# A change to a kernel

A Trainium2 kernel in Tile for eight cores. Each change is traced through the code before it is run; then its result is given, and at the end why.

## The inputs

From the reference program:

~~~python
D_MODEL = 1024
BATCH = 1
SEQ = 512
DEPTH = 1
N_META = 16
N_ATTN_HEADS = 16
QK_NOPE_DIM = 64
QK_ROPE_DIM = 32
QK_HEAD_DIM = QK_NOPE_DIM + QK_ROPE_DIM
V_HEAD_DIM = 64
Q_LORA_RANK = 384
KV_LORA_RANK = 256
ROPE_THETA = 10000.0
ATTN_WIDTH = N_ATTN_HEADS * V_HEAD_DIM
Q_BLOCK = 128
SSD_EXPAND = 2
SSD_WIDTH = SSD_EXPAND * D_MODEL
SSD_HEAD_DIM = 64
N_SSD_HEADS = SSD_WIDTH // SSD_HEAD_DIM
N_SSD_GROUPS = 4
D_STATE = 128
CONV_WIDTH = 5
CONV_DIM = SSD_WIDTH + 2 * N_SSD_GROUPS * D_STATE
CHUNK = 128
N_BRANCHES = 2
NORM_EPS = 1e-6
IN_SPLITS = (Q_LORA_RANK, KV_LORA_RANK, QK_ROPE_DIM, ATTN_WIDTH, SSD_WIDTH, CONV_DIM, 2 * N_SSD_HEADS, N_BRANCHES * D_MODEL)
IN_DIM = Q_LORA_RANK + KV_LORA_RANK + QK_ROPE_DIM + ATTN_WIDTH + SSD_WIDTH + CONV_DIM + 2 * N_SSD_HEADS + N_BRANCHES * D_MODEL
kernel_name = "hybrid_mla_ssd_meta_encoder"
_drawn_inputs = setup_float32
def setup_float32(seed: int = 0) -> dict:
    key = jax.random.key(0)
    ks = jax.random.split(key, 20)
    f32 = jnp.float32
    nrm = lambda k, shape, s: jax.random.normal(k, shape, f32) * s
    gain = lambda k, shape: 1.0 + 0.02 * jax.random.normal(k, shape, f32)
    u = jax.random.uniform(ks[10], (DEPTH, 2, N_SSD_HEADS), f32)
    dt0 = jnp.exp(u * (math.log(0.1) - math.log(0.001)) + math.log(0.001))
    dt_bias = dt0 + jnp.log(-jnp.expm1(-dt0))
    a_log = jnp.log(jax.random.uniform(ks[11], (DEPTH, 2, N_SSD_HEADS), f32, 1.0, 16.0))
    return {
        "x": jax.random.normal(ks[0], (BATCH, SEQ, D_MODEL), f32),
        "meta_tokens": nrm(ks[1], (N_META, D_MODEL), 1.0),
        "norm_w": gain(ks[2], (DEPTH, D_MODEL)),
        "w_in": nrm(ks[3], (DEPTH, D_MODEL, IN_DIM), D_MODEL ** -0.5),
        "q_norm_w": gain(ks[4], (DEPTH, Q_LORA_RANK)),
        "w_uq": nrm(ks[5], (DEPTH, Q_LORA_RANK, N_ATTN_HEADS * QK_HEAD_DIM), Q_LORA_RANK ** -0.5),
        "kv_norm_w": gain(ks[6], (DEPTH, KV_LORA_RANK)),
        "w_ukv": nrm(ks[7], (DEPTH, KV_LORA_RANK, N_ATTN_HEADS * (QK_NOPE_DIM + V_HEAD_DIM)), KV_LORA_RANK ** -0.5),
        "w_attn_proj": nrm(ks[8], (DEPTH, ATTN_WIDTH, D_MODEL), ATTN_WIDTH ** -0.5),
        "conv_w": nrm(ks[9], (DEPTH, CONV_WIDTH, CONV_DIM), CONV_WIDTH ** -0.5),
        "conv_b": nrm(ks[12], (DEPTH, CONV_DIM), 0.02),
        "dt_bias": dt_bias,
        "a_log": a_log,
        "d_skip": 1.0 + 0.1 * jax.random.normal(ks[13], (DEPTH, N_SSD_HEADS), f32),
        "ssd_norm_w": gain(ks[14], (DEPTH, SSD_WIDTH)),
        "w_ssd_proj": nrm(ks[15], (DEPTH, SSD_WIDTH, D_MODEL), SSD_WIDTH ** -0.5),
        "w_out": nrm(ks[16], (DEPTH, D_MODEL, D_MODEL), D_MODEL ** -0.5),
        "final_norm_w": gain(ks[17], (D_MODEL,)),
    }
def setup_float32(seed=0):
    import zlib
    import numpy as np
    out = dict(_drawn_inputs(seed))
    spreads = {}
    factors = {'meta_tokens': 3.518,
     'norm_w': 3.812,
     'q_norm_w': 8.0,
     'kv_norm_w': 8.0,
     'conv_b': 30.056,
     'ssd_norm_w': 46.888,
     'final_norm_w': 8.258,
     'd_skip': 8.0}
    for name, (base, spread) in spreads.items():
        noise = np.random.default_rng([zlib.crc32(name.encode()), seed]).standard_normal(out[name].shape)
        drawn = base * np.exp(spread * noise) if base else spread * noise
        out[name] = __import__('jax').numpy.asarray(drawn.astype(out[name].dtype))
    for name, factor in factors.items():
        out[name] = (out[name] * factor).astype(out[name].dtype)
    return out
def setup_inputs():
    return {k: jnp.asarray(v).astype(jnp.bfloat16) for k, v in setup_float32(0).items()}
~~~

## The kernel

This version passes the check below.

~~~python
from contextlib import ExitStack
import numpy as np
import ml_dtypes
from concourse import mybir
import concourse.bass as bass
BF = mybir.dt.bfloat16
F32 = mybir.dt.float32
AF = mybir.ActivationFunctionType
OP = mybir.AluOpType
AX = mybir.AxisListType
ALL = ("core_a", "core_b", "hbm")
GROUPS = [list(range(8))]
EPS = 1e-6
def input_shard_spec():
    return {
        "x": (None, ALL, None),
        "w_uq": (None, None, ALL),
        "w_ukv": (None, None, ALL),
        "a_log": (None, None, ALL),
        "d_skip": (None, ALL),
        "ssd_norm_w": (None, ALL),
    }
def _tables():
    i = np.arange(128)
    ident = np.eye(128)
    t1f = (i[:, None] > i[None, :]) * 1.0
    t2f = (i[:, None] <= i[None, :]) * 1.0
    t1b = (i[:, None] < i[None, :]) * 1.0
    t2b = (i[:, None] >= i[None, :]) * 1.0
    sq = np.stack([ident, t1f, t2f, t1b, t2b], 1).astype(ml_dtypes.bfloat16)
    pair = ((i[:, None] % 64) == (i[None, :] % 64)).astype(np.float32)
    inv = (10000.0 ** (-np.arange(0, 32, 2, dtype=np.float32) / 32)).astype(np.float32)
    ang = np.arange(528, dtype=np.float32)[:, None] * inv[None, :]
    cos, sin = np.cos(ang), np.sin(ang)
    cc = np.concatenate([cos, cos], 1)
    ss = np.concatenate([-sin, sin], 1)
    cq = np.concatenate([cc[16:].T, cc[16:].T], 0)
    sq2 = np.concatenate([ss[16:].T, ss[16:].T], 0)
    ropeq = np.stack([cq, sq2], 1).astype(ml_dtypes.bfloat16)
    rows = np.concatenate([np.concatenate([16 + 64 * r + np.arange(64), np.arange(16)]) for r in range(8)])
    ropek = np.concatenate([cc[rows], ss[rows]], 1).astype(np.float32)
    sel = np.eye(64).reshape(64, 2, 32).astype(ml_dtypes.bfloat16)
    return sq, pair, ropeq, ropek, sel
def kernel(tc, ins, outs):
    nc = tc.nc
    x, meta, w_in = ins["x"][0], ins["meta_tokens"], ins["w_in"][0]
    out = outs[0][0]
    sq_np, pair_np, ropeq_np, ropek_np, sel_np = _tables()
    sq_d = nc.inline_tensor(sq_np, name="tri_tables")
    pair_d = nc.inline_tensor(pair_np, name="pair_table")
    ropeq_d = nc.inline_tensor(ropeq_np, name="ropeq_table")
    ropek_d = nc.inline_tensor(ropek_np, name="ropek_table")
    sel_d = nc.inline_tensor(sel_np, name="sel_table")
    wv = w_in.rearrange("(k p) c -> p k c", p=128)
    with tc.sbuf_pool(name="sb", bufs=1) as sb, tc.sbuf_pool(name="work", bufs=3) as wk, \
            tc.psum_pool(name="ps", bufs=8) as pp, tc.manual_schedule(), ExitStack() as stack:
        n = [0]
        def st(shape, dt=BF, name=None):
            n[0] += 1
            return sb.tile(shape, dt, name=name or f"t{n[0]}")
        def bank(name="bank"):
            return pp.tile([128, 512], F32, name=name, tag="bank")
        dma = nc.sync.dma_start
        V, S, P, T = nc.vector, nc.scalar, nc.gpsimd, nc.tensor
        def dep(a, b, kind="NoSync"):
            tc.add_manual_dep(a.ins, b.ins.name, mybir.DependencyInfo(
                getattr(mybir.DependencyClass, kind), mybir.DependencyReason.DATA), reason="order")
        xo = st([80, 1024], name="xo")
        ones = st([128, 128], name="ones")
        V.memset(ones[:], 1.0)
        st4 = st([128, 16], F32, name="st4")
        S.preload_act_table_set("natural_log_exp_and_others")
        sd = nc.scalar.dma_start
        tri = st([128, 5, 128], name="tri")
        ident = tri[:, 0, :]
        T1 = [tri[:, 1, :], tri[:, 3, :]]
        T2 = [tri[:, 2, :], tri[:, 4, :]]
        rowsv = st([8, 128], name="rowsv")
        rows2 = st([2, 128], name="rows2")
        alog = st([128, 2, 4], name="alog")
        dtb = st([80, 64], name="dtb")
        dma(out=xo[0:64, :], in_=x)
        sd(out=xo[64:80, :], in_=meta[:, :])
        dma(out=tri[:], in_=sq_d[:])
        sd(out=rowsv[:], in_=ins["norm_w"][0].rearrange("(a b) -> a b", b=128))
        wl = sb.tile([128, 8, 736], BF, name="wl", tag="wl")
        dma(out=wl[:, :, 0:288], in_=wv[:, :, 384:672])
        sd(out=alog[:], in_=ins["a_log"][0].unsqueeze(0).broadcast_to([128, 2, 4]))
        sd(out=dtb[:], in_=ins["dt_bias"][0].rearrange("a b -> (a b)").unsqueeze(0).broadcast_to([80, 64]))
        dma(out=wl[:, :, 288:352], in_=wv[:, :, 6816:6880])
        pid = nc.sync.partition_id()
        grp = pid // 2
        wBC = sb.tile([128, 8, 2, 128], BF, name="wBC", tag="t1")
        wX = sb.tile([128, 8, 256], BF, name="wX", tag="t3")
        wZ = sb.tile([128, 8, 384], BF, name="wZ", tag="t5")
        wM = sb.tile([128, 8, 256], BF, name="wM", tag="t4")
        ropek = st([80, 64], F32, name="ropek")
        nrw = st([80, 640], name="nrw")
        dma(out=wX[:], in_=wv[:, :, bass.ds(pid * 256 + 3744, 256)])
        dma(out=ropek[:], in_=ropek_d[bass.ds(pid * 80, 80), :])
        dma(out=nrw[:, 384:640], in_=ins["kv_norm_w"][0:1, :].broadcast_to([80, 256]))
        dsk = st([128, 4], name="dsk")
        sel = st([64, 2, 4], name="sel")
        cwr = st([6, 512], name="cwr")
        cw = ins["conv_w"][0]
        cb = ins["conv_b"]
        wuq = st([128, 3, 2, 96], name="wuq")
        wukv = st([128, 2, 2, 128], name="wukv")
        ropeq = st([64, 2, 512], name="ropeq")
        wA = st([128, 8, 1024], name="wA")
        wS = st([128, 16, 1024], name="wS")
        wO = st([128, 8, 1024], name="wO")
        wAv = ins["w_attn_proj"][0].rearrange("(k p) c -> p k c", p=128)
        wSv = ins["w_ssd_proj"][0].rearrange("(k p) c -> p k c", p=128)
        wOv = ins["w_out"][0].rearrange("(k p) c -> p k c", p=128)
        xres = st([128, 512], name="xres")
        fw = st([128, 512], name="fw")
        pair = st([128, 128], F32, name="pair")
        def more_loads(gate_on):
            first = dma(out=wl[:, :, 352:736], in_=wv[:, :, 0:384])
            dep(first, gate_on, "Sync")
            dma(out=nrw[:, 0:384], in_=ins["q_norm_w"][0:1, :].broadcast_to([80, 384]))
            dma(out=wZ[:, :, 0:256], in_=wv[:, :, bass.ds(pid * 256 + 1696, 256)])
            dma(out=wZ[:, :, 256:384], in_=wv[:, :, bass.ds(pid * 128 + 672, 128)])
            dma(out=sel[:], in_=sel_d[:, :, bass.ds(pid * 4, 4)])
            dma(out=dsk[:], in_=ins["d_skip"][0:1, :].broadcast_to([128, 4]))
            dma(out=cwr[1:6, 0:256], in_=cw[:, bass.ds(pid * 256, 256)])
            dma(out=cwr[1:6, 256:512].rearrange("t (b c) -> t b c", b=2),
                in_=cw[:, 2048:3072].rearrange("t (b c) -> t b c", b=2)[:, :, bass.ds(grp * 128, 128)])
            dma(out=cwr[0:1, 0:256], in_=cb[0:1, bass.ds(pid * 256, 256)])
            dma(out=cwr[0:1, 256:512].rearrange("t (b c) -> t b c", b=2),
                in_=cb[0:1, 2048:3072].rearrange("t (b c) -> t b c", b=2)[:, :, bass.ds(grp * 128, 128)])
            dma(out=rows2[:], in_=ins["ssd_norm_w"][0].rearrange("(a b) -> a b", b=128))
            dma(out=wuq[:], in_=ins["w_uq"][0].rearrange("(k p) (h c) -> p k h c", p=128, h=2))
            dma(out=wukv[:], in_=ins["w_ukv"][0].rearrange("(k p) (h c) -> p k h c", p=128, h=2))
            dma(out=ropeq[:], in_=ropeq_d[:])
        def proj_loads(gate_on):
            first = dma(out=wBC[:, :, 0, :], in_=wv[:, :, bass.ds(grp * 128 + 5792, 128)])
            dep(first, gate_on, "Sync")
            dma(out=wBC[:, :, 1, :], in_=wv[:, :, bass.ds(grp * 128 + 6304, 128)])
            dma(out=wM[:], in_=wv[:, :, bass.ds(pid * 256 + 6880, 256)])
        def late_loads():
            for h in range(2):
                dma(out=xres[64 * h:64 * h + 64, :], in_=x[:, 512 * h:512 * h + 512])
                dma(out=fw[64 * h:64 * h + 64, :],
                    in_=ins["final_norm_w"][512 * h:512 * h + 512].unsqueeze(0).broadcast_to([64, 512]))
            dma(out=pair[:], in_=pair_d[:])
            late = []
            for dst, src, n_ in ((wS, wSv, 16), (wA, wAv, 8), (wO, wOv, 8)):
                for k in range(n_):
                    dd = dma(out=dst[:, k, :], in_=src[:, k, :])
                    if len(late) >= 3:
                        dep(dd, late[-3], "Sync")
                    late.append(dd)
        wd = st([128, 512], name="wd")
        V.memset(wd[:], 0.0)
        mhalf = st([128, 4], F32, name="mhalf")
        P.memset(mhalf[:], -0.5)
        epst = st([128, 4], F32, name="epst")
        P.memset(epst[:], EPS)
        inv512 = st([1, 1], name="inv512")
        P.memset(inv512[:], 1.0 / 512)
        def warm(cnt, cols=512):
            if not cnt:
                return
            b = bank("warm_ps")
            for _ in range(cnt):
                T.matmul(b[:, 0:cols], lhsT=ones[:], rhs=wd[:, 0:cols], start=True, stop=True)
        def rstd(dst, src, act=False):
            r_, n_ = dst.shape[0], dst.shape[1]
            if act:
                S.activation(dst, src, AF.Ln, bias=epst[0:r_, 0:1])
                S.activation(dst, dst, AF.Exp, scale=-0.5)
                return
            else:
                P.tensor_tensor(out=dst, in0=src, in1=epst[0:r_, 0:n_], op=OP.add)
            P.tensor_tensor(out=dst, in0=dst, in1=mhalf[0:r_, 0:n_], op=OP.pow)
        def hv(ap):
            return ap.rearrange("p (h q) -> p h q", h=4)
        def bc(ap, m=128):
            return ap.unsqueeze(2).broadcast_to([m, 4, 64])
        uT = st([128, 8, 528], name="uT")
        latT = st([128, 6, 8, 64], name="latT")
        grx = st([128, 8, 2, 64], name="grx")
        yrx = st([128, 8, 3, 64], name="yrx")
        orx = st([128, 8, 64], name="orx")
        cc = stack.enter_context(tc.collective(
            replica_groups=GROUPS, shared_outs=[uT[:], latT[:], grx[:], orx[:], yrx[:]], sems=6))
        slots = list(cc.sems)
        def send(dst, src, pat_kind, pat):
            sem = slots.pop(0)
            inc = cc.remote_dma_broadcast_einops(dst, src, remote_sem=sem, **{pat_kind: pat})
            cc.wait_inc(sem, inc, acquire=[dst])
        sqs = wk.tile([128, 1024], BF, name="sqs", bufs=1)
        S.activation(sqs[0:80, :], xo[:], AF.Square, scale=1.0 / 32, accum_out=st4[0:80, 0:1])
        rstd(st4[0:80, 1:2], st4[0:80, 0:1], True)
        ea = st([128, 2, 4], F32, name="ea")
        S.activation(ea[:], alog[:], AF.Exp)
        S.preload_act_table_set("softplus")
        warm(9)
        rows_ps = bank("rows_ps")
        T.matmul(rows_ps[:, 0:8], lhsT=rowsv[:], rhs=ident[0:8, 0:8], start=True, stop=True)
        vec = st([128, 8], F32, name="vec")
        V.tensor_copy(out=vec[:], in_=rows_ps[:, 0:8])
        dg = st([80, 80], name="dg")
        V.tensor_scalar(out=dg[:], in0=ident[0:80, 0:80], scalar1=st4[0:80, 1:2], scalar2=None, op0=OP.mult)
        uo = st([128, 8, 80], name="uo")
        for half in range(2):
            b = bank("ut_ps")
            bv = b[:, 0:320].rearrange("p (k t) -> p k t", k=4)
            for k in range(4):
                T.matmul(bv[:, k, :], lhsT=xo[:, (4 * half + k) * 128:(4 * half + k + 1) * 128], rhs=dg[:], start=True, stop=True)
            uo_ev = V.tensor_tensor(out=uo[:, 4 * half:4 * half + 4, :], in0=bv,
                            in1=vec[:, 4 * half:4 * half + 4].unsqueeze(2).broadcast_to([128, 4, 80]), op=OP.mult)
            send(uT[:, 4 * half:4 * half + 4, 16:528].rearrange("p k (r t) -> p k r t", r=8),
                 uo[:, 4 * half:4 * half + 4, 0:64], "repeat", "R p k t -> S p k R t")
        more_loads(uo_ev)
        def ux(k):
            return uT[:, k, 16:528]
        def lx(k, c=None):
            v = latT[:, k].rearrange("p r f -> p (r f)")
            return v if c is None else v[:, 128 * c:128 * c + 128]
        pad = {}
        for nm in ("x0", "x1", "B", "C"):
            pt = st([128, 532], name="pad" + nm)
            pad[nm] = pt
            P.memset(pt[:, 0:2], 0.0)
            P.memset(pt[:, 530:532], 0.0)
        qT = st([128, 2, 512], name="qT")
        kT = st([128, 2, 528], name="kT")
        Va = st([128, 5, 2, 64], name="Va")
        lo = st([128, 6, 80], name="lo")
        dt = st([128, 2, 5, 4], F32, name="dt")
        P.memset(kT[96:97], 1.0)
        P.memset(lo[:, 5, :], 0.0)
        P.memset(dt[:], 0.0)
        P.tensor_copy(out=uT[:, :, 0:16], in_=uo[:, :, 64:80])
        def in_proj(*pairs, act=False):
            bb = [(pad[nm], w, bank("in_ps"), bank("in_ps")) for nm, w in pairs]
            for kh in range(2):
                for pt, w, b, m in bb:
                    for k in range(4 * kh, 4 * kh + 4):
                        T.matmul(b[:, 0:264], lhsT=w[:, k, :], rhs=uT[:, k, 0:264], start=(k == 0), stop=(k == 7))
                        T.matmul(m[:, 0:264], lhsT=w[:, k, :], rhs=uT[:, k, 264:528], start=(k == 0), stop=(k == 7))
            for pt, w, b, m in bb:
                for o_, i_ in ((pt[:, 2:266], b[:, 0:264]), (pt[:, 266:530], m[:, 0:264])):
                    if act:
                        S.activation(o_, i_, AF.Copy)
                    else:
                        V.tensor_copy(out=o_, in_=i_)
        kps = bank("kv_ps")
        for k in range(8):
            T.matmul(kps[0:80, 0:352], lhsT=uo[:, k, :], rhs=wl[:, k, 0:352], start=(k == 0), stop=(k == 7))
        lat = st([80, 640], name="lat")
        kr1 = st([80, 32], F32, name="kr1")
        kr2 = st([80, 32], F32, name="kr2")
        kpe = st([80, 32], name="kpe")
        dtr = st([80, 64], F32, name="dtr")
        dtl = st([80, 64], name="dtl")
        V.tensor_tensor(out=dtr[:], in0=kps[0:80, 288:352], in1=dtb[:], op=OP.add)
        S.activation(sqs[0:80, 0:256], kps[0:80, 0:256], AF.Square, scale=1.0 / 16, accum_out=st4[0:80, 4:5])
        S.activation(dtl[:], dtr[:], AF.Softplus)
        S.preload_act_table_set("silu_and_others")
        V.tensor_tensor(out=kr1[:], in0=kps[0:80, 256:288], in1=ropek[:, 0:32], op=OP.mult)
        V.tensor_tensor(out=kr2[:, 0:16], in0=kps[0:80, 272:288], in1=ropek[:, 32:48], op=OP.mult)
        V.tensor_tensor(out=kr2[:, 16:32], in0=kps[0:80, 256:272], in1=ropek[:, 48:64], op=OP.mult)
        V.tensor_tensor(out=kpe[:], in0=kr1[:], in1=kr2[:], op=OP.add)
        rstd(st4[0:80, 5:6], st4[0:80, 4:5])
        V.scalar_tensor_tensor(out=lat[:, 384:640], in0=kps[0:80, 0:256], scalar=st4[0:80, 5:6], in1=nrw[:, 384:640], op0=OP.mult, op1=OP.mult)
        warm(6)
        in_proj(("x0", wX[:, :, 0:128]), ("x1", wX[:, :, 128:256]))
        lps = bank("lat_ps")
        lv = lps[:, 0:480].rearrange("p (a t) -> p a t", a=6)
        T.matmul(lv[0:64, 5, :], lhsT=dtl[:], rhs=ident[0:80, 0:80], start=True, stop=True)
        T.matmul(lv[64:96, 5, :], lhsT=kpe[:], rhs=ident[0:80, 0:80], start=True, stop=True)
        for a in (3, 4):
            T.matmul(lv[:, a, :], lhsT=lat[:, a * 128:(a + 1) * 128], rhs=ident[0:80, 0:80], start=True, stop=True)
        V.tensor_copy(out=lo[0:96, 5, :], in_=lv[0:96, 5, :])
        V.tensor_copy(out=lo[:, 3:5, :], in_=lv[:, 3:5, :])
        qps = bank("q_ps")
        for k in range(8):
            T.matmul(qps[0:80, 0:384], lhsT=uo[:, k, :], rhs=wl[:, k, 352:736], start=(k == 0), stop=(k == 7))
        S.activation(sqs[0:80, 0:384], qps[0:80, 0:384], AF.Square, scale=384.0 ** -0.5, accum_out=st4[0:80, 2:3])
        rstd(st4[0:80, 3:4], st4[0:80, 2:3])
        V.scalar_tensor_tensor(out=lat[:, 0:384], in0=qps[0:80, 0:384], scalar=st4[0:80, 3:4], in1=nrw[:, 0:384], op0=OP.mult, op1=OP.mult)
        diag = sb.tile([128, 20, 128], BF, name="diag", tag="t6")
        cvec = st([128, 26], F32, name="cvec")
        def mk_diag(j, E=None):
            for k in range(5):
                if E is None:
                    V.tensor_scalar(out=diag[:, 5 * j + k, :], in0=ident, scalar1=cvec[:, 6 * j + k + 1:6 * j + k + 2], scalar2=None, op0=OP.mult)
                else:
                    E.tensor_scalar(out=diag[:, 5 * j + k, :], in0=ident, scalar1=cvec[:, 6 * j + k + 1:6 * j + k + 2], scalar2=0.0, op0=OP.mult, op1=OP.add)
        zf = st([128, 3, 512], name="zf")
        def zproj(j):
            b = bank("z_ps")
            for k in range(8):
                T.matmul(b[:], lhsT=wZ[:, k, j * 128:(j + 1) * 128], rhs=ux(k), start=(k == 0), stop=(k == 7))
            S.activation(zf[:, j, :], b[:], AF.Silu)
        zproj(0)
        lps = bank("lat_ps")
        lv = lps[:, 0:240].rearrange("p (a t) -> p a t", a=3)
        for a in range(3):
            T.matmul(lv[:, a, :], lhsT=lat[:, a * 128:(a + 1) * 128], rhs=ident[0:80, 0:80], start=True, stop=True)
        lo_ev = V.tensor_copy(out=lo[:, 0:3, :], in_=lv)
        send(latT[:], lo[:, :, 0:64], "repeat", "R p k t -> S p k R t")
        proj_loads(lo_ev)
        late_loads()
        zproj(1)
        cv_ps = bank("cvv_ps")
        for j in range(4):
            T.matmul(cv_ps[:, j * 6:j * 6 + 6], lhsT=cwr[:, j * 128:j * 128 + 128], rhs=ident[0:6, 0:6], start=True, stop=True)
        T.matmul(cv_ps[:, 24:26], lhsT=rows2[:], rhs=ident[0:2, 0:2], start=True, stop=True)
        V.tensor_copy(out=cvec[:], in_=cv_ps[:, 0:26])
        zproj(2)
        dp = bank("dt_ps")
        selv = sel[:].rearrange("p d h -> p (d h)")
        for c in range(4):
            T.matmul(dp[:, c * 8:c * 8 + 8], lhsT=latT[0:64, 5, 2 * c:2 * c + 2, :].rearrange("p r f -> p (r f)"), rhs=selv, start=True, stop=True)
        T.matmul(dp[0:16, 32:40], lhsT=lo[0:64, 5, 64:80], rhs=selv, start=True, stop=True)
        V.tensor_copy(out=dt[:, :, 1:5, :], in_=dp[:, 0:32].rearrange("p (c d h) -> p d c h", c=4, d=2))
        V.tensor_copy(out=dt[0:16, :, 0, :], in_=dp[0:16, 32:40].rearrange("p (d h) -> p d h", d=2))
        wpe = st([128, 3, 4, 32], name="wpe")
        wnp = st([128, 3, 2, 64], name="wnp")
        wkn = st([128, 2, 2, 64], name="wkn")
        wvv = st([128, 2, 2, 64], name="wvv")
        P.tensor_copy(out=wnp[:], in_=wuq[:, :, :, 0:64])
        P.tensor_copy(out=wpe[:, :, 0:2, :], in_=wuq[:, :, :, 64:96])
        P.tensor_copy(out=wpe[:, :, 2:4, 0:16], in_=wuq[:, :, :, 80:96])
        P.tensor_copy(out=wpe[:, :, 2:4, 16:32], in_=wuq[:, :, :, 64:80])
        P.tensor_copy(out=wkn[:], in_=wukv[:, :, :, 0:64])
        P.tensor_copy(out=wvv[:], in_=wukv[:, :, :, 64:128])
        for h in range(2):
            P.tensor_copy(out=kT[64:96, h, 0:512].rearrange("p (r f) -> p r f", r=8), in_=latT[64:96, 5])
            P.tensor_copy(out=kT[64:96, h, 512:528], in_=lo[64:96, 5, 64:80])
        dA = st([128, 2, 5, 4], F32, name="dA")
        for d in range(2):
            V.scalar_tensor_tensor(out=dA[:, d], in0=dt[:, d], scalar=-1.0,
                                   in1=ea[:, d].unsqueeze(1).broadcast_to([128, 5, 4]), op0=OP.mult, op1=OP.mult)
        dAb = st([128, 2, 5, 4], name="dAb")
        V.tensor_copy(out=dAb[:], in_=dA[:])
        dskv = st([128, 2], F32, name="dskv")
        dskd = st([128, 2, 128], name="dskd")
        for a in range(2):
            P.tensor_copy(out=dskv[64 * a:64 * a + 64, :], in_=dsk[64 * a:64 * a + 64, :].rearrange("p (t a) -> p a t", a=2)[:, a, :])
        for t in range(2):
            P.tensor_scalar(out=dskd[:, t, :], in0=ident, scalar1=dskv[:, t:t + 1], scalar2=0.0, op0=OP.mult, op1=OP.add)
        ta = st([128, 2, 4, 4, 128], name="ta")
        for c in range(1, 5):
            for d in range(2):
                P.tensor_tensor(out=ta[:, d, c - 1], in0=T1[d].unsqueeze(1).broadcast_to([128, 4, 128]),
                                in1=dAb[:, d, c, :].unsqueeze(2).broadcast_to([128, 4, 128]), op=OP.mult)
        Bf = st([128, 528], name="Bf")
        Cf = st([128, 512], name="Cf")
        Bt = st([128, 5, 128], name="Bt")
        def conv_f(nm, dst, j):
            b = bank("cv_ps")
            for k in range(5):
                T.matmul(b[:], lhsT=diag[:, 5 * j + k, :], rhs=pad[nm][:, 16 + k:528 + k], start=(k == 0), stop=(k == 4))
            S.activation(dst, b[:], AF.Silu, bias=cvec[:, 6 * j:6 * j + 1])
        def conv_all(nm, dst, j):
            bb = [bank("cv_ps"), bank("cv_ps")]
            for k in range(5):
                for a in range(2):
                    T.matmul(bb[a][:, 0:264], lhsT=diag[:, 5 * j + k, :], rhs=pad[nm][:, 264 * a + k:264 * a + k + 264], start=(k == 0), stop=(k == 4))
            for a in range(2):
                S.activation(dst[:, 264 * a:264 * a + 264], bb[a][:, 0:264], AF.Silu, bias=cvec[:, 6 * j:6 * j + 1])
        def b_tok():
            b = bank("bt_ps")
            for c in range(4):
                T.matmul(b[:, c * 128:(c + 1) * 128], lhsT=Bf[:, 16 + c * 128:16 + (c + 1) * 128], rhs=ident, start=True, stop=True)
            V.tensor_copy(out=Bt[:, 1:5, :].rearrange("p a b -> p (a b)"), in_=b[:])
        xt = st([128, 5, 256], name="xt")
        xf = st([128, 2, 528], name="xf")
        def x_tok(t):
            b = bank("xt_ps")
            for c in range(4):
                T.matmul(b[:, c * 128:(c + 1) * 128], lhsT=xf[:, t, 16 + c * 128:16 + (c + 1) * 128], rhs=ident, start=True, stop=True)
            o_, i_ = xt[:, 1:5, t * 128:(t + 1) * 128], b[:].rearrange("p (c f) -> p c f", c=4)
            if t == 0:
                V.tensor_copy(out=o_, in_=i_)
            else:
                S.activation(o_, i_, AF.Copy)
        def meta_tok():
            b = bank("mt_ps")
            for i in range(3):
                T.matmul(b[0:16, i * 128:(i + 1) * 128], lhsT=(xf[:, i, 0:16] if i < 2 else Bf[:, 0:16]), rhs=ident, start=True, stop=True)
            V.tensor_copy(out=xt[0:16, 0, :], in_=b[0:16, 0:256])
            V.tensor_copy(out=Bt[0:16, 0, :], in_=b[0:16, 256:384])
        def qkv():
            kx, km = bank("kx_ps"), bank("km_ps")
            for k in range(2):
                T.matmul(kx[:], lhsT=wkn[:, k].rearrange("p a b -> p (a b)"), rhs=lx(3 + k), start=(k == 0), stop=(k == 1))
                T.matmul(km[:, 0:16], lhsT=wkn[:, k].rearrange("p a b -> p (a b)"), rhs=lo[:, 3 + k, 64:80], start=(k == 0), stop=(k == 1))
            for h in range(2):
                S.activation(kT[0:64, h, 0:512], kx[64 * h:64 * h + 64, :], AF.Copy)
                V.tensor_copy(out=kT[0:64, h, 512:528], in_=km[64 * h:64 * h + 64, 0:16])
            qn, qp = bank("qn_ps"), bank("qp_ps")
            for k in range(3):
                T.matmul(qp[:], lhsT=wpe[:, k].rearrange("p a b -> p (a b)"), rhs=lx(k), start=(k == 0), stop=(k == 2))
            for k in range(3):
                T.matmul(qn[:], lhsT=wnp[:, k].rearrange("p a b -> p (a b)"), rhs=lx(k), start=(k == 0), stop=(k == 2))
            r1 = wk.tile([64, 512], BF, name="r1", bufs=1)
            r2 = wk.tile([64, 512], BF, name="r2", bufs=1)
            V.tensor_tensor(out=r1[:], in0=qp[0:64, :], in1=ropeq[:, 0, :], op=OP.mult)
            V.tensor_tensor(out=r2[:], in0=qp[64:128, :], in1=ropeq[:, 1, :], op=OP.mult)
            S.activation(qT[0:64, 0, :], qn[0:64, :], AF.Copy)
            S.activation(qT[0:64, 1, :], qn[64:128, :], AF.Copy)
            for h in range(2):
                V.tensor_tensor(out=qT[64:96, h, :], in0=r1[32 * h:32 * h + 32, :], in1=r2[32 * h:32 * h + 32, :], op=OP.add)
        def vproj():
            vb, vm = bank("v_ps"), bank("vm_ps")
            for c in range(4):
                for k in range(2):
                    T.matmul(vb[:, c * 128:(c + 1) * 128], lhsT=lx(3 + k, c), rhs=wvv[:, k].rearrange("p a b -> p (a b)"),
                             start=(k == 0), stop=(k == 1))
            for k in range(2):
                T.matmul(vm[0:16, 0:128], lhsT=lo[:, 3 + k, 64:80], rhs=wvv[:, k].rearrange("p a b -> p (a b)"), start=(k == 0), stop=(k == 1))
            for h in range(2):
                S.activation(Va[:, 0:4, h, 0:64], vb[:].rearrange("p (c h q) -> p c h q", c=4, h=2)[:, :, h, :], AF.Copy)
            V.tensor_copy(out=Va[0:16, 4, :, 0:64], in_=vm[0:16, 0:128].rearrange("p (h q) -> p h q", h=2))
        mx = st([128, 2, 4, 2], F32, name="mx")
        nmx = st([128, 2, 4], name="nmx")
        def smax(h):
            smb = bank("sm_ps")
            for c in range(4):
                b = bank("s_ps")
                T.matmul(b[:], lhsT=qT[0:96, h, c * 128:(c + 1) * 128], rhs=kT[0:96, h, 0:512], start=True, stop=True)
                T.matmul(smb[:, c * 16:c * 16 + 16], lhsT=qT[0:96, h, c * 128:(c + 1) * 128], rhs=kT[0:96, h, 512:528], start=True, stop=True)
                V.tensor_reduce(out=mx[:, h, c, 0:1], in_=b[:], axis=AX.X, op=OP.max)
            V.tensor_reduce(out=mx[:, h, :, 1:2], in_=smb[:, 0:64].rearrange("p (c f) -> p c f", c=4), axis=AX.X, op=OP.max)
            m2 = wk.tile([128, 4], F32, name="m2")
            V.tensor_tensor(out=m2[:].unsqueeze(2), in0=mx[:, h, :, 0:1], in1=mx[:, h, :, 1:2], op=OP.max)
            V.tensor_scalar(out=nmx[:, h, :], in0=m2[:], scalar1=-1.0, scalar2=None, op0=OP.mult)
        def mrow(h):
            mb = bank("mrow_ps")
            for c in range(4):
                T.matmul(mb[96:97, c * 128:(c + 1) * 128], lhsT=nmx[:, h, c:c + 1], rhs=ident, start=True, stop=True)
            S.activation(qT[96:97, h, :], mb[96:97, :], AF.Copy)
        PT = sb.tile([128, 5, 2, 512], BF, name="PT", tag="wl")
        expf = S.activation
        def st_exp(h, c):
            M = 128 if c < 4 else 16
            b = bank("st_ps")
            T.matmul(b[0:M, :], lhsT=kT[0:97, h, c * 128:c * 128 + M], rhs=qT[0:97, h, :], start=True, stop=True)
            expf(PT[0:M, c, h, :], b[0:M, :], AF.Exp, scale=96.0 ** -0.5)
        obk = {}
        pss = sb.tile([128, 2, 512], BF, name="pss", tag="t1")
        a2o = st([128, 8, 64], name="a2o")
        def psum_p(E, t, a=None):
            E.tensor_tensor(out=pss[:], in0=PT[:, t], in1=(pss[:] if a is None else PT[:, a]), op=OP.add)
        def pv(t, first=False, last=False):
            if first:
                obk[0] = bank("o_ps")
            M = 128 if t < 4 else 16
            for h in range(2):
                T.matmul(obk[0][64 * h:64 * h + 64, :], lhsT=Va[0:M, t, h, :], rhs=PT[0:M, t, h, :], start=first, stop=last)
        def pl(src, M, first=False, last=False):
            if first:
                obk[1] = bank("l_ps")
            for h in range(2):
                T.matmul(obk[1][64 * h:64 * h + 64, :], lhsT=ones[0:M, 0:64], rhs=src[0:M, h], start=first, stop=last)
        def attn_out():
            rl = sb.tile([128, 512], F32, name="rl", tag="t2")
            V.tensor_tensor(out=rl[:], in0=obk[0][:], in1=zf[:, 2, :], op=OP.mult)
            ll = wk.tile([128, 512], F32, name="ht", bufs=1)
            S.preload_act_table_set("natural_log_exp_and_others")
            S.activation(ll[:], obk[1][:], AF.Ln)
            S.activation(ll[:], ll[:], AF.Exp, scale=-1.0)
            return rl, ll
        def attn_send(rl, ll):
            V.tensor_tensor(out=a2o[:].rearrange("p s f -> p (s f)"), in0=rl[:], in1=ll[:], op=OP.mult)
            send(orx[:], a2o[:], "rearrange", "R p S f -> S p R f")
        a2g = st([128, 8, 2, 64], name="a2g")
        mgb = {}
        def gates(t, ks=range(8)):
            if 0 in ks:
                mgb[t] = bank("m_ps")
            b = mgb[t]
            for k in ks:
                T.matmul(b[:], lhsT=wM[:, k, t * 128:(t + 1) * 128], rhs=ux(k), start=(k == 0), stop=(k == 7))
            if 7 in ks:
                expf(a2g[:, :, t, :], b[:].rearrange("p (s f) -> p s f", s=8), AF.Tanh, scale=0.5)
        fac = st([128, 80], F32, name="fac")
        wfac = st([128, 28], F32, name="wfac")
        so = 48
        def factors():
            eb = bank("ex_ps")
            for o, w_, l_, d, c0, c1 in ((0, 16, T1[0], 0, 0, 4), (16, 12, T1[1], 1, 2, 5), (48, 16, T2[0], 0, 1, 5), (64, 16, T2[1], 1, 1, 5)):
                T.matmul(eb[:, o:o + w_], lhsT=l_, rhs=dAb[:, d, c0:c1, :], start=True, stop=True)
            T.matmul(eb[:, 28:52].rearrange("p (j d h) -> p j d h", j=3, d=2)[:, :, 0, :], lhsT=ones[:], rhs=dAb[:, 0, 1:4, :], start=True, stop=True)
            for j in range(2):
                T.matmul(eb[:, 32 + 8 * j:36 + 8 * j], lhsT=ones[:], rhs=dAb[:, 1, 3 - j, :], start=True, stop=True)
            expf(fac[:], eb[:, 0:80], AF.Exp)
            for o, w_, d, c0, c1 in ((0, 16, 0, 0, 4), (16, 12, 1, 2, 5)):
                V.tensor_tensor(out=wfac[:, o:o + w_].rearrange("p (c h) -> p c h", h=4),
                                in0=fac[:, o:o + w_].rearrange("p (c h) -> p c h", h=4), in1=dt[:, d, c0:c1, :], op=OP.mult)
        Gm = st([128, 2, 4, 128], name="Gm")
        def gmat():
            gb = bank("g_ps")
            for c in range(4):
                T.matmul(gb[:, c * 128:(c + 1) * 128], lhsT=Bf[:, 16 + c * 128:16 + (c + 1) * 128], rhs=Cf[:, c * 128:(c + 1) * 128], start=True, stop=True)
            for d in range(2):
                V.tensor_tensor(out=Gm[:, d], in0=gb[:].rearrange("p (c l) -> p c l", c=4),
                                in1=T2[d].unsqueeze(1).broadcast_to([128, 4, 128]), op=OP.mult)
        xdt = sb.tile([128, 2, 5, 256], BF, name="xdt", tag="t5")
        def xdt_c(c):
            for d in range(2):
                P.tensor_tensor(out=hv(xdt[:, d, c, :]), in0=hv(xt[:, c, :]), in1=bc(dt[:, d, c, :]), op=OP.mult)
        Hin = sb.tile([128, 5, 2, 256], BF, name="Hin", tag="t6")
        xwa = sb.tile([128, 8, 256], BF, name="xwa", tag="t1")
        xwb = sb.tile([128, 8, 256], BF, name="xwb", tag="t3")
        xws = {}
        def weigh(d, E):
            for s_ in (range(0, 4) if d == 0 else (4, 3) if E is P else (2,)):
                M = 16 if s_ == 0 else 128
                col = 4 * s_ if d == 0 else 16 + 4 * (s_ - 2)
                xw = (xwa if d == 0 else xwb)[:, s_, :]
                E.tensor_tensor(out=hv(xw[0:M, :]), in0=hv(xt[0:M, s_, :]), in1=bc(wfac[0:M, col:col + 4], M), op=OP.mult)
                xws[(d, s_)] = xw
        hb = {}
        def states():
            for j in range(1, 5):
                hb[j] = bank("h_ps")
                for d, s_ in ((0, j - 1), (1, 5 - j)):
                    if (d, s_) in xws:
                        M = 16 if s_ == 0 else 128
                        T.matmul(hb[j][:, 256 * d:256 * d + 256], lhsT=Bt[0:M, s_, :], rhs=xws[(d, s_)][0:M], start=True, stop=True)
        def recur(j):
            w_ = 512 if j < 4 else 256
            if j == 1:
                S.activation(Hin[:, 1].rearrange("p d f -> p (d f)"), hb[1][:], AF.Copy)
                return
            o_ = Hin[:, j].rearrange("p d f -> p (d f)")[:, 0:w_]
            i_ = Hin[:, j - 1].rearrange("p d f -> p (d f)")[:, 0:w_]
            col = 28 + 8 * (j - 2)
            ht = wk.tile([128, 512], F32, name="ht", bufs=1)
            V.tensor_tensor(out=ht[:, 0:w_].rearrange("p (h q) -> p h q", q=64), in0=i_.rearrange("p (h q) -> p h q", q=64),
                            in1=fac[:, col:col + w_ // 64].unsqueeze(2).broadcast_to([128, w_ // 64, 64]), op=OP.mult)
            V.tensor_tensor(out=o_, in0=ht[:, 0:w_], in1=hb[j][:, 0:w_], op=OP.add)
        mms = {}
        ees = {}
        def seg(c):
            sg = bank("seg_ps")
            for h in range(4):
                for d in range(2):
                    T.matmul(sg[:, h * 128:(h + 1) * 128], lhsT=ta[:, d, c - 1, h, :], rhs=T2[d], start=(d == 0), stop=(d == 1))
            ees[c] = wk.tile([128, 4, 128], BF, name="ee", bufs=4)
            expf(ees[c][:].rearrange("p a b -> p (a b)"), sg[:], AF.Exp)
        def mmul(c):
            for d in range(2):
                mm = wk.tile([128, 4, 128], BF, name="mm", bufs=4) if d == 0 else ees[c]
                V.tensor_tensor(out=mm[:], in0=ees[c][:], in1=Gm[:, d, c - 1, :].unsqueeze(1).broadcast_to([128, 4, 128]), op=OP.mult)
                mms[(c, d)] = mm
        ysf = st([128, 2, 512], name="ysf")
        yq = st([128, 2, 512], name="yq")
        a2y = st([128, 8, 3, 64], name="a2y")
        yo_t = {}
        def yoff(c):
            tts = yo_t[c] = []
            for d in ([0, 1] if c < 4 else [0]):
                fb = bank("yo_ps")
                T.matmul(fb[:, 0:256], lhsT=Cf[:, (c - 1) * 128:c * 128], rhs=Hin[:, c if d == 0 else 4 - c, d, :], start=True, stop=True)
                tt = wk.tile([128, 256], BF, name="tt", bufs=4)
                V.tensor_tensor(out=hv(tt[:]), in0=hv(fb[:, 0:256]), in1=bc(fac[:, so + 16 * d + 4 * (c - 1):so + 16 * d + 4 * c]), op=OP.mult)
                tts.append(tt)
        def ychunk(c):
            tts = yo_t[c]
            yb = bank("y_ps")
            cs = slice((c - 1) * 128, c * 128)
            for t in range(2):
                r_ = yb[:, t * 128:(t + 1) * 128]
                for i, tt in enumerate(tts):
                    T.matmul(r_, lhsT=tt[:, t * 128:(t + 1) * 128], rhs=ident, start=(i == 0), stop=False)
                for d in range(2):
                    for a in range(2):
                        h = 2 * t + a
                        T.matmul(r_[64 * a:64 * a + 64], lhsT=xdt[:, d, c, h * 64:h * 64 + 64], rhs=mms[(c, d)][:, h, :], start=False, stop=False)
                T.matmul(r_, lhsT=dskd[:, t, :], rhs=xf[:, t, 16 + (c - 1) * 128:16 + c * 128], start=False, stop=True)
            V.tensor_tensor(out=ysf[:, :, cs], in0=yb[:, 0:256].rearrange("p (t l) -> p t l", t=2), in1=zf[:, 0:2, cs], op=OP.mult)
            (P if c < 3 else V).tensor_tensor(out=yq[:, :, cs], in0=ysf[:, :, cs], in1=ysf[:, :, cs], op=OP.mult)
            for t in range(2):
                o_, i_, w_ = a2y[:, 2 * c - 2:2 * c, t, :], ysf[:, t, cs].rearrange("p (s f) -> p s f", s=2), cvec[:, 24 + t:25 + t]
                if c < 4:
                    S.activation(o_, i_, AF.Copy, scale=w_)
                else:
                    V.tensor_scalar(out=o_, in0=i_, scalar1=w_, scalar2=None, op0=OP.mult)
        ssqb = []
        def yssq(cs, act):
            if not ssqb:
                ssqb.append(bank("ssq_ps"))
            for t in range(2):
                T.matmul(ssqb[0][:, cs], lhsT=ones[:], rhs=yq[:, t, cs], start=(t == 0), stop=(t == 1))
            o_, i_ = a2y[:, cs.start // 64:cs.stop // 64, 2, :], ssqb[0][:, cs].rearrange("p (s f) -> p s f", f=64)
            if act:
                S.activation(o_, i_, AF.Copy)
            else:
                V.tensor_copy(out=o_, in_=i_)
        gate = sb.tile([128, 2, 512], BF, name="gate", tag="t4")
        def gate_in(br):
            b = bank("gt_ps")
            for h in range(2):
                for r in range(2):
                    for t in range(2):
                        T.matmul(b[64 * h:64 * h + 64, r * 256 + t * 128:r * 256 + t * 128 + 128],
                                 lhsT=grx[:, br * 4 + h * 2 + r, t, :], rhs=ident, start=True, stop=True)
            S.activation(gate[:, br, :], b[:], AF.Identity, bias=1.0)
        qkv()
        S.preload_act_table_set("exp_and_others")
        factors()
        mk_diag(0)
        in_proj(("B", wBC[:, :, 0, :]), act=True)
        mk_diag(1)
        smax(0)
        in_proj(("C", wBC[:, :, 1, :]), act=True)
        mk_diag(2, P)
        mk_diag(3, P)
        seg(1)
        seg(2)
        smax(1)
        seg(3)
        seg(4)
        S.preload_act_table_set("silu_and_others")
        conv_all("x0", xf[:, 0, :], 0)
        conv_all("x1", xf[:, 1, :], 1)
        conv_all("B", Bf[:], 2)
        conv_f("C", Cf[:], 3)
        x_tok(0)
        x_tok(1)
        S.preload_act_table_set("exp_and_others")
        b_tok()
        meta_tok()
        weigh(0, V)
        weigh(1, P)
        weigh(1, V)
        gmat()
        for c in (2, 1, 3, 4):
            xdt_c(c)
        mrow(0)
        mrow(1)
        gates(0)
        states()
        recur(1)
        mmul(2)
        recur(2)
        vproj()
        for t in (4, 0):
            for h in range(2):
                st_exp(h, t)
        recur(3)
        gates(1, range(0, 4))
        for h in range(2):
            st_exp(h, 1)
        yoff(2)
        mmul(1)
        recur(4)
        gates(1, range(4, 8))
        send(grx[:], a2g[:], "rearrange", "R p S a f -> S p R a f")
        for h in range(2):
            st_exp(h, 2)
        psum_p(P, 0, 1)
        ychunk(2)
        yoff(1)
        mmul(3)
        for h in range(2):
            st_exp(h, 3)
        pv(4, first=True)
        pv(0)
        ychunk(1)
        yoff(3)
        mmul(4)
        pv(1)
        pv(2)
        pl(PT[:, 4], 16, first=True)
        pl(PT[:, 2], 128)
        pl(PT[:, 3], 128)
        pl(pss, 128, last=True)
        pv(3, last=True)
        rl_ll = attn_out()
        ychunk(3)
        attn_send(*rl_ll)
        yoff(4)
        yssq(slice(0, 384), True)
        ychunk(4)
        yssq(slice(384, 512), False)
        send(yrx[:], a2y[:], "rearrange", "R p S a f -> S p R a f")
        gate_in(0)
        gate_in(1)
        rsum = st([1, 4, 2, 64], name="rsum")
        rg = st([128, 4], F32, name="rg")
        ysb = {}
        def ysp(g, ks=range(4)):
            if 0 in ks:
                ysb[g] = bank("ysp_ps")
            for k in ks:
                kt = 4 * g + k
                for h in range(2):
                    T.matmul(ysb[g][64 * h:64 * h + 64, :], lhsT=yrx[:, kt // 2, kt % 2, :], rhs=wS[:, kt, 512 * h:512 * h + 512], start=(k == 0), stop=(k == 3))
        def ysum(g):
            if g == 0:
                V.tensor_scalar(out=acc[:], in0=ysb[g][:], scalar1=rg[:, 0:1], scalar2=None, op0=OP.mult)
            else:
                V.scalar_tensor_tensor(out=acc[:], in0=ysb[g][:], scalar=rg[:, g:g + 1], in1=acc[:], op0=OP.mult, op1=OP.add)
        yab = [bank("ya_ps"), bank("ya_ps")]
        def yap(q):
            for k in range(8):
                for h in range(2):
                    T.matmul(yab[q][64 * h:64 * h + 64, 0:256], lhsT=orx[:, k, :], rhs=wA[:, k, 512 * h + 256 * q:512 * h + 256 * q + 256],
                             start=(k == 0), stop=(k == 7))
        yap(0)
        mixa = st([128, 512], name="mixa")
        mixs = st([128, 512], name="mixs")
        mixu = yq[:, 0, :]
        mixt = st([128, 512], name="mixt")
        mT = st([128, 4, 2, 64], name="mT")
        yap(1)
        for q in range(2):
            cs = slice(256 * q, 256 * q + 256)
            V.tensor_tensor(out=mixa[:, cs], in0=yab[q][:, 0:256], in1=gate[:, 0, cs], op=OP.mult)
        ysq = yrx[0:1, :, 2, :].rearrange("p (g e) f -> p g e f", e=2)
        V.tensor_tensor(out=rsum[:], in0=ysq[:, :, 0, :].unsqueeze(2).broadcast_to([1, 4, 2, 64]),
                        in1=ysq[:, :, 1, :].unsqueeze(2).broadcast_to([1, 4, 2, 64]), op=OP.add)
        acc = sb.tile([128, 512], F32, name="acc", tag="t2")
        ysp(0, (0, 1))
        rp = bank("rg_ps")
        for g_ in range(4):
            T.matmul(rp[:, g_:g_ + 1], lhsT=rsum[:, g_].rearrange("p a b -> p (a b)"), rhs=inv512[:], start=True, stop=True)
        rstd(rg[:], rp[:, 0:4], True)
        ysp(0, (2, 3))
        ysp(1)
        ysum(0)
        ysp(2)
        ysum(1)
        P.tensor_tensor(out=mixs[:], in0=acc[:], in1=gate[:, 1, :], op=OP.mult)
        V.scalar_tensor_tensor(out=mixu, in0=ysb[2][:], scalar=rg[:, 2:3], in1=gate[:, 1, :], op0=OP.mult, op1=OP.mult)
        ysp(3)
        ob = [bank("out_ps") for _ in range(2)]
        mtb = [bank("mt_ps") for _ in range(2)]
        def mix(q):
            cs = slice(256 * q, 256 * q + 256)
            V.scalar_tensor_tensor(out=mixt[:, cs], in0=ysb[3][:, cs], scalar=rg[:, 3:4], in1=gate[:, 1, cs], op0=OP.mult, op1=OP.mult)
            for j in range(2):
                jj = 2 * q + j
                for i, src in enumerate((mixa, mixu, mixs, mixt)):
                    T.matmul(mtb[q][:, j * 128:(j + 1) * 128], lhsT=src[:, jj * 128:(jj + 1) * 128], rhs=ident, start=(i == 0), stop=(i == 3))
            S.activation(mT[:, 2 * q:2 * q + 2].rearrange("p a b c -> p (a b c)"), mtb[q][:, 0:256], AF.Copy, scale=0.5)
        def outp(q, js):
            for j in js:
                for hh in range(2):
                    for h in range(2):
                        T.matmul(ob[q][64 * h:64 * h + 64, 0:256], lhsT=mT[:, j, hh, :],
                                 rhs=wO[:, hh * 4 + j, 512 * h + 256 * q:512 * h + 256 * q + 256], start=False, stop=(j == 3 and hh == 1))
        hf = st([128, 512], name="hf")
        mix(0)
        for q in range(2):
            T.matmul(ob[q][:, 0:256], lhsT=ident, rhs=xres[:, 256 * q:256 * q + 256], start=True, stop=False)
        mix(1)
        outp(0, (0, 1))
        outp(1, (0, 1))
        outp(0, (2, 3))
        outp(1, (2, 3))
        for q in range(2):
            cs = slice(256 * q, 256 * q + 256)
            S.activation(sqs[:, 0:256], ob[q][:, 0:256], AF.Square, scale=1.0 / 32, accum_out=st4[:, 8 + q:9 + q])
            V.tensor_tensor(out=hf[:, cs], in0=ob[q][:, 0:256], in1=fw[:, cs], op=OP.mult)
        b = bank("fs_ps")
        for q in range(2):
            T.matmul(b[:, 0:1], lhsT=pair[:], rhs=st4[:, 8 + q:9 + q], start=(q == 0), stop=(q == 1))
        rstd(st4[:, 10:11], b[:, 0:1], True)
        fo = st([128, 512], name="fo")
        V.tensor_scalar(out=fo[:], in0=hf[:], scalar1=st4[:, 10:11], scalar2=None, op0=OP.mult)
        frx = sb.tile([128, 8, 512], BF, name="frx", tag="wl")
        stack.pop_all().close()
        with tc.collective(replica_groups=GROUPS, shared_outs=[frx[:]], sems=2) as c2:
            for h in range(2):
                ps_ = slice(64 * h, 64 * h + 64)
                inc = c2.remote_dma_broadcast_einops(frx[ps_], fo[ps_], remote_sem=c2.sems[h], repeat="R p f -> S p R f")
                c2.wait_inc(c2.sems[h], inc, acquire=[frx[ps_]])
        for h in range(2):
            dma(out=out[:, 512 * h:512 * h + 512].rearrange("(r t) c -> t r c", r=8), in_=frx[64 * h:64 * h + 64, :, :])
~~~

## The check

Each version is built for the chip and then run in the instruction-level simulator with its race detector on. The run must end, and the outputs must be finite and agree with the reference within bounds. A version can fail by a data race, a semaphore race, a deadlock, NaN or inf, wrong values, a read of memory that it has not written, or a refusal by the build. The simulator fills memory that was never written with NaN and refuses most reads of bytes that still belong to an earlier tile. Tile gives a tile its slot at its first write; tiles of one tag take their slots in the order in which the code first writes them, while other ready work may be reordered; a deadlock over slots is found when the kernel is built.

## Change 1, to the kernel above

~~~diff
--- before.py
+++ after.py
@@ -3,6 +3,8 @@
 import ml_dtypes
 from concourse import mybir
 import concourse.bass as bass
+from concourse.libnrt import PhysicalAddress, get_dma_mask_from_physical, logical_to_physical_core_id
+from concourse.kernels.custom_comms.operand import DstId, remote_transfer
 BF = mybir.dt.bfloat16
 F32 = mybir.dt.float32
 AF = mybir.ActivationFunctionType
@@ -676,12 +678,12 @@
         pl(PT[:, 3], 128)
         pl(pss, 128, last=True)
         pv(3, last=True)
+        yoff(4)
         rl_ll = attn_out()
         ychunk(3)
         attn_send(*rl_ll)
-        yoff(4)
+        ychunk(4)
         yssq(slice(0, 384), True)
-        ychunk(4)
         yssq(slice(384, 512), False)
         send(yrx[:], a2y[:], "rearrange", "R p S a f -> S p R a f")
         gate_in(0)
@@ -771,10 +773,18 @@
         V.tensor_scalar(out=fo[:], in0=hf[:], scalar1=st4[:, 10:11], scalar2=None, op0=OP.mult)
         frx = sb.tile([128, 8, 512], BF, name="frx", tag="wl")
         stack.pop_all().close()
-        with tc.collective(replica_groups=GROUPS, shared_outs=[frx[:]], sems=2) as c2:
-            for h in range(2):
-                ps_ = slice(64 * h, 64 * h + 64)
-                inc = c2.remote_dma_broadcast_einops(frx[ps_], fo[ps_], remote_sem=c2.sems[h], repeat="R p f -> S p R f")
-                c2.wait_inc(c2.sems[h], inc, acquire=[frx[ps_]])
-        for h in range(2):
-            dma(out=out[:, 512 * h:512 * h + 512].rearrange("(r t) c -> t r c", r=8), in_=frx[64 * h:64 * h + 64, :, :])
+        with tc.collective(replica_groups=GROUPS, shared_outs=[frx[:]], sems=1) as c2:
+            for arm in tc.SwitchCoreId([mybir.EngineType.Pool, mybir.EngineType.SP]):
+                rank = arm.logical % 8
+                first = arm.logical - rank
+                def phys(r):
+                    return logical_to_physical_core_id(first + r, arm.node_id_4, trn_type="TRN2")
+                home = PhysicalAddress.from_phys(phys(0))
+                mask = get_dma_mask_from_physical(phys(rank), home.phys)
+                c2.remote_dma_fused([remote_transfer(dst_ids=[DstId(rid=home.rid, pnc=home.pnc)], dma_engine_mask=mask,
+                                                     remote_sem=c2.sems[0].sem, src=fo[:], dst=frx[:, rank, :])])
+                if rank == 0:
+                    total = sum(bin(get_dma_mask_from_physical(phys(r), home.phys)).count("1") for r in range(8))
+                    c2.wait_inc(c2.sems[0], total, acquire=[frx[:]])
+                    for h in range(2):
+                        dma(out=out[:, 512 * h:512 * h + 512].rearrange("(r t) c -> t r c", r=8), in_=frx[64 * h:64 * h + 64, :, :])
~~~

### Trace

1. Hunks in order.
 - Imports: adds `PhysicalAddress`, `get_dma_mask_from_physical`, `logical_to_physical_core_id`, `DstId`, `remote_transfer`.
 - Attention tail: `yoff(4)` moves ahead of `attn_out()`, and `ychunk(4)` ahead of `yssq(slice(0, 384), True)`. Touched: tags `bank` (8) and `tt` (4), tiles `Hin`, `fac`, `ysf`, `yq`, `a2y`, `ssqb`.
 - Output: two broadcasts of `fo` halves to all eight cores become one transfer per core into `frx[:, rank, :]` of rank 0. The collective's semaphores go from 2 to 1. The wait and both output DMAs sit under `if rank == 0`.

2. Inputs of the moved `yoff(4)`. With c=4 the d list is `[0]`. The matmul reads `Cf[:, 384:512]` and `Hin[:, 4, 0, :]`. `recur(4)` has `w_ = 256`, so it writes exactly the d=0 half of `Hin[:, 4]`, and it is coded much earlier, before `gates(1, range(4, 8))`. The scale is `fac[:, 60:64]`, filled by `expf(fac[:], eb[:, 0:80], ...)`. All operands exist before the new position.

3. Slots of `tt`. `yoff(2)` takes two, and `ychunk(2)` consumes them. `yoff(1)` takes the next two, and `ychunk(1)` consumes them before `yoff(3)`. `yoff(3)` reuses the pair from chunk 2. The fifth-from-reuse question: does `yoff(4)` need a slot that only a later instruction frees? It takes a slot of the chunk 1 pair, whose readers are the matmuls of `ychunk(1)`, already ahead on the TensorE queue. `yoff(3)`'s pair stays live until `ychunk(3)`; three of four slots are held. This closes.

4. PSUM banks. At the moved `yoff(4)`, `obk[0]` and `obk[1]` are held until `attn_out`. `hb[4]` was last read in `recur(4)`, the `ychunk(1)` bank by V and the `yoff(3)` banks by V, all earlier in code. The new `fb` is therefore a third held bank, read by the multiply directly behind it. Next come `y_ps` for 3, `y_ps` for 4, then `ssq_ps`. No eight are pinned by later work, so no cycle over slots appears.

5. VectorE order. The `yoff(4)` multiply now precedes `rl`. Its matmul is issued after `pv(3, last=True)` on TensorE, which needs the last `PT` exponentials. Could V wait on something that waits for V? The matmul depends on `Cf`, `Hin` and a bank; none is produced by the later `rl`. It costs only time.

6. `ychunk(4)` before the first `yssq`. `yssq(0:384)` reads `yq[:, t, 0:384]`, written by chunks 2, 1 and 3; 3 precedes it. `ychunk(4)` writes `ysf` and `yq` columns 384:512 and `a2y[:, 6:8, 0:2, :]` by V. The scalar copy writes `a2y[:, 0:6, 2, :]`, and the last V copy `a2y[:, 6:8, 2, :]`. Ranges are disjoint. `mms[(4, d)]` come from `mmul(4)`, earlier. `xdt` for c=4 is earlier too.

7. The sum bank. Both `yssq` calls share `ssqb[0]`. The second call's start matmul clears written-bits for the bank, as the Trainium skill's PSUM page states, but not data, and the first group is complete by then. The scalar read of 0:384 against the TensorE write of 384:512 is the same bank, where Tile serializes the two engines. Order of these two calls is unchanged, so it closes.

8. Semaphore pops. `send` takes orx in `attn_send`, then yrx after both `yssq`. That order is unchanged, and six slots still serve uT twice, latT, grx, orx, yrx.

9. Shapes of the new transfer. `fo` is [128, 512] BF; `frx[:, rank, :]` is [128, 512] BF. Rank 3 fills slot 3 only, so eight writers cover `frx` [128, 8, 512] without overlap. The old pattern `"R p f -> S p R f"` also placed the sender's `fo` at the sender's slot. The store `"(r t) c -> t r c"` with r=8 still takes partitions 0:64 for columns 0:512 and 64:128 for 512:1024. Values at rank 0 therefore match.

10. Old bytes under `frx`. Tag `wl` with one slot held `wl`, then `PT`. `PT`'s last readers are the `st_exp`/`pv`/`pl`/`psum_p` uses, long before. Can rank 5 write into rank 0's `frx` while rank 0 still uses `PT`? `shared_outs=[frx[:]]` is still given to `tc.collective`, and rank 5 cannot finish `fo` until it has rank 0's `yrx`, sent after rank 0's PT work: `attn_send` data depends on all `pv`/`pl`, and `orx` from rank 0 feeds `yap`. The data dependence alone orders it.

11. Semaphore arithmetic. Every core sends with a mask from `get_dma_mask_from_physical(phys(rank), home.phys)`. Rank 0 waits for `total`, the sum over r=0..7 of the popcount of that same mask. If each engine in a mask posts one increment, as the skill's DMA page describes for an engine's last descriptor, the wait is met only when all have posted, since `total` is the full count. Whether `remote_transfer` counts exactly one per engine is in helper code that is not printed. The self transfer from rank 0 is included on both sides.

12. Single semaphore for eight transfers. The hazard of sharing concerns intermediate thresholds; here only the full total is awaited, and only once. No partial count is used. On ranks 1 to 7 the semaphore receives no increment and has no wait.

13. Order of consumption. `c2.wait_inc(..., acquire=[frx[:]])` covers the whole tile, and both output DMAs read inside it, in the same arm. `SwitchCoreId` names Pool and SP; the stores are `nc.sync.dma_start`, on SP. The source `fo` is written by V before the switch, and Tile carries that dependency.

14. Output on the other cores. Previously each core stored the full `out`. Now ranks 1 to 7 store nothing. Does the check read their copies? The printed text does not say whether replicated outputs are read from one core or all. Were all read, unwritten memory would be NaN there. The specification of outputs is left out, so this remains open.

15. Weighing. The reorder closes on slots, banks and data. The transfer closes on shapes, coverage and a full-total wait. The riskiest new access is the remote write into rank 0's `frx` followed by the SP read, closed by `c2.wait_inc(c2.sems[0], total, acquire=[frx[:]])`. Two residual risks rest on unseen code: the increment per engine and which cores' outputs are compared; the latter would show as NaN. No printed line shows a fault, so the forecast is a pass with moderate confidence.

Verdict before the run: it passes the check (chance of passing: 62 in 100).

### Result

The version passed the check.

## Why change 1 passed

A near version read memory that it had not written, or went out of bounds:

~~~text
concourse.bass_interp.WorkerFailure: Worker process crashed during simulation: 2 (exit code 1), 3 (exit code 1), 5 (exit code 1), 6 (exit code 1), 7 (exit code 1)
Worker 2 raised RuntimeError: Attempt to read data for sbuf tensor frx_1197 (id: 129) accessed memory that's potentially conflicting with
- PT_467 (line 442, id: 81)
(The other workers' errors are in this exception's `raised`, and on stderr.)
~~~

From that version to this one:

~~~diff
--- before.py
+++ after.py
@@ -775,5 +775,5 @@
         stack.pop_all().close()
         with tc.collective(replica_groups=GROUPS, shared_outs=[frx[:]], sems=1) as c2:
-            for arm in tc.SwitchCoreId([mybir.EngineType.Pool]):
+            for arm in tc.SwitchCoreId([mybir.EngineType.Pool, mybir.EngineType.SP]):
                 rank = arm.logical % 8
                 first = arm.logical - rank
@@ -787,4 +787,4 @@
                     total = sum(bin(get_dma_mask_from_physical(phys(r), home.phys)).count("1") for r in range(8))
                     c2.wait_inc(c2.sems[0], total, acquire=[frx[:]])
-        for h in range(2):
-            dma(out=out[:, 512 * h:512 * h + 512].rearrange("(r t) c -> t r c", r=8), in_=frx[64 * h:64 * h + 64, :, :])
+                    for h in range(2):
+                        dma(out=out[:, 512 * h:512 * h + 512].rearrange("(r t) c -> t r c", r=8), in_=frx[64 * h:64 * h + 64, :, :])
~~~

The risky spot is the read of `frx` by the two output stores. In the near version only rank 0 announced a count and acquired `frx`, but the stores stood after the switch, so every core ran them. Workers 2, 3, 5, 6 and 7 are reported as crashed, and the message for worker 2 says `frx_1197` was read while its bytes were potentially conflicting with `PT_467`. Both tiles use `tag="wl"` with one slot. All eight cores send to `home`, which is `phys(0)`, so no remote write ever lands in the other cores' `frx`; their bytes still belong to `PT`. Why workers 4 and 8 are missing from the list is not shown.

The passing version puts `dma(out=out[...], in_=frx[...])` under `if rank == 0:`, behind `c2.wait_inc(c2.sems[0], total, acquire=[frx[:]])`. The wait itself holds no engine; it makes this core's later reads of `frx` wait for `total`, which counts all eight senders' masks. SP is now in the switch's engine list, and the stores issue on SP. The deciding rule, from the message and the code: a core may read `frx` only where someone filled that core's copy. The pass also shows that the check accepts stores from rank 0 alone.

On a chip. No chip run of this version is shown, and a pass in the simulator leaves that open.

The trace in hindsight. Steps 9, 11 and 13 decided it: eight slices fill rank 0's `frx`, the full total is awaited, and the reads stand in that arm. One step is false in part. Step 12: "On ranks 1 to 7 the semaphore receives no increment and has no wait." No remote increment reaches those cores, but the join after the switch pads their count up to the largest that any arm announced, and the end of the kernel waits for every announced count. For the same reason the near version's stores did not hang on the other cores: they waited for the padded count and then read bytes that nobody had filled. Step 3 holds: with four slots and allocations 2, 2, 2, 1, `yoff(3)` takes chunk 2's pair and `yoff(4)` one of chunk 1's, after which three of four slots are held. The order in step 10 holds too, though `st_exp`, listed there among the readers of `PT`, only writes it. Steps 11 and 14 rested on unprinted code; the result settles both doubts.

To carry over. When a broadcast becomes a gather to one core, check that every read of the receiving buffer runs only on that core, behind its `acquire`; elsewhere the buffer was never filled, and here its bytes still belong to the earlier tile of the tag.
